# A change to a kernel

A Trainium2 kernel in Tile. Each change is traced through the code before it is run; then its result is given, and at the end why.

## The inputs

From the reference program:

~~~python
D_MODEL = 1024
BATCH = 1
SEQ = 1024
DEPTH = 2
CHUNK = 64
Q_BLOCK = 128
EPS = 1e-6
D_FF = 4 * D_MODEL
A_HEADS = 4
A_DQK = 128
A_DV = D_MODEL // A_HEADS
B_HEADS = 8
B_NOPE = 128
B_ROPE = 64
B_VDIM = D_MODEL // B_HEADS
B_QLORA = 384
B_KVLORA = 256
ROPE_THETA = 10000.0
N_A = DEPTH // 2
N_B = DEPTH - N_A
A_PROJ = A_HEADS * (2 * A_DQK + A_DV) + D_MODEL + 2 * A_HEADS
kernel_name = "yoco_mlstm_mla_hybrid"
~~~

The reference program's inputs, by name, type and shape:

~~~text
x: float32 [1, 1024, 1024]
c: float32 [1, 1024]
positions: int32 [1, 1024]
mod_w: float32 [2, 1024, 6144]
mod_b: float32 [2, 6144]
norm_g: float32 [2, 4, 1024]
ffn_w1: float32 [2, 1024, 4096]
ffn_w2: float32 [2, 4096, 1024]
a_w_in: float32 [1, 1024, 3080]
a_b_gates: float32 [1, 8]
a_head_norm: float32 [1, 4, 256]
a_w_out: float32 [1, 1024, 1024]
b_w_qa: float32 [1, 1024, 384]
b_q_norm: float32 [1, 384]
b_w_qb: float32 [1, 384, 1536]
b_w_o: float32 [1, 1024, 1024]
kv_mod_w: float32 [1024, 2048]
kv_mod_b: float32 [2048]
kv_norm: float32 [1024]
w_dkv: float32 [1024, 320]
kv_lora_norm: float32 [256]
w_ukv: float32 [256, 2048]
~~~

## The kernel

This version passes the check below. Parts that the changes do not touch are left out, as marked.

~~~python
from collections import deque
from contextlib import ExitStack
import numpy as np
import concourse.bass as bass
import concourse.tile as tile
from concourse import mybir
from concourse.masks import make_identity
F32 = mybir.dt.float32
F32R = mybir.dt.float32r
BF16 = mybir.dt.bfloat16
I32 = mybir.dt.int32
AF = mybir.ActivationFunctionType
ALU = mybir.AluOpType
AX = mybir.AxisListType
PSUM = bass.MemoryType.PSUM
DRAM = bass.MemoryType.DRAM
D = 1024
SEQ = 1024
P = 128
NT = SEQ // P
KD = D // P
DFF = 4096
NF = DFF // P
FG = 4
AH = 4
ADV = 256
BH = 8
NOPE = 128
ROPE = 64
QL = 384
KVL = 256
EPS = 1e-6
NEG = -1e30
UW = 1032
NU = 52
TC_ARGS = dict(schedule_with_timeline_sim=True)
RSQRT_MAGIC = float(0x5F3759DF - 2**22 - 2**31)
ROUND_MAGIC = 12582912.0
def _two_pi_pieces():
    rest, out = 2.0 * np.pi, []
    for bits in (9, 21, 33):
        c = np.floor(rest * 2.0**bits) / 2.0**bits if bits < 33 else float(np.float32(rest))
        out.append(float(c))
        rest -= c
    return out
def bcast(ap, n):
    return bass.AP(tensor=ap.tensor, offset=ap.offset, ap=[[0, P], [1, n]])
def finish(steps):
    while True:
        try:
            next(steps)
        except StopIteration as e:
            return e.value
class Trunk:
    def __init__(self, ctx, tc, out, T, stop=None, dbg=None):
        self.tc, self.nc, self.out, self.T = tc, tc.nc, out, T
        self.V, self.S, self.G, self.PE = tc.nc.vector, tc.nc.scalar, tc.nc.gpsimd, tc.nc.tensor
        self.dma = tc.nc.sync.dma_start
        e = ctx.enter_context
        self.cp = e(tc.tile_pool(name="const", bufs=1))
        self.up = e(tc.tile_pool(name="unit", bufs=NU))
        self.wp = e(tc.tile_pool(name="work", bufs=2))
        self.pp = e(tc.tile_pool(name="psum", bufs=1, space=PSUM))
        self.dp = e(tc.tile_pool(name="dram", bufs=1, space=DRAM))
        self.n = 0
        self.todo, self.loaded, self.ready = deque(), deque(), {}
        self.ahead, self.early = 2, 2
        self.stop, self.dbg = stop, dbg or {}
    def nm(self, s):
        self.n += 1
        return f"{s}_{self.n}"
    def U(self, s="u", dt=F32):
        return self.up.tile([P, UW], dt, tag="u", name=self.nm(s))
    def C(self, s, shape, dt=F32):
        return self.cp.tile(shape, dt, tag=s, name=s)
    def W(self, s, shape, dt=F32, bufs=None):
        return self.wp.tile(shape, dt, tag=s, name=self.nm(s), **({"bufs": bufs} if bufs else {}))
    def MM(self):
        return self.pp.tile([P, 1024], F32, tag="mm", name=self.nm("mm"), bufs=2)
    def SM(self):
        return self.pp.tile([P, 512], F32, tag="sm", name=self.nm("sm"), bufs=4)
    def split(self, hi, lo, src):
        self.S.copy(hi, src)
        self.V.tensor_tensor(out=lo, in0=src, in1=hi.bitcast(F32), op=ALU.subtract)
    def split_scaled(self, hi, lo, src):
        c = float(np.float32((NOPE + ROPE) ** -0.5))
        self.S.activation(hi, src, AF.Copy, scale=c)
        self.V.scalar_tensor_tensor(out=lo, in0=src, scalar=c, in1=hi.bitcast(F32), op0=ALU.mult, op1=ALU.subtract)
    def plan(self, key, parts, n, split=None):
        self.todo.append((key, parts, n, split))
    def _raw(self):
        key, parts, n, split = self.todo.popleft()
        raw = self.U("raw")
        for view, src in parts:
            self.dma(out=view(raw), in_=src)
        self.loaded.append((key, raw, n, split))
    def _split(self):
        if not self.loaded:
            self._raw()
        key, raw, n, split = self.loaded.popleft()
        hi, lo = self.U("whi", F32R), self.U("wlo", F32R)
        if split is None:
            self.split(hi[:, :n], lo[:, :n], raw[:, :n])
        else:
            split(hi, lo, raw)
        self.ready[key] = (hi, lo)
    def pump(self):
        while len(self.ready) < self.ahead and (self.todo or self.loaded):
            self._split()
        while len(self.loaded) < self.early and self.todo:
            self._raw()
    def take(self, key):
        while key not in self.ready:
            self._split()
        w = self.ready.pop(key)
        self.pump()
        return w
    def mm3(self, out, a, b, start, stop):
        mm = self.PE.matmul
        mm(out, a[0], b[0], start=start, stop=False)
        mm(out, a[0], b[1], start=False, stop=False)
        mm(out, a[1], b[0], start=False, stop=stop)
    def rsqrt(self, ssq, n, scale):
        V = self.V
        v, y, t = (self.W(f"rs{c}", [P, 4], bufs=8)[:, :n] for c in "vyt")
        V.tensor_scalar(out=v, in0=ssq, scalar1=0.5 * scale, scalar2=0.5 * EPS, op0=ALU.mult, op1=ALU.add)
        V.tensor_scalar(out=y.bitcast(I32), in0=v.bitcast(I32), scalar1=-0.5, scalar2=RSQRT_MAGIC, op0=ALU.mult, op1=ALU.add)
# ... lines 128 to 135 left out
    def rms(self, src, n, junk):
        ssq = self.W("ssq", [P, 1], bufs=8)
        self.S.activation(junk[:, :n], src, AF.Square, accum_out=ssq)
        return self.rsqrt(ssq, 1, 1.0 / n)
    def transposes(self, out, srcs):
        for j, s in enumerate(srcs):
            self.PE.transpose(out[: s.shape[-1], j * P : j * P + s.shape[0]], s, self.ident[: s.shape[0], : s.shape[0]])
    def consts(self):
        T, V, S, G, PE, dma = self.T, self.V, self.S, self.G, self.PE, self.dma
        rb = self.U("rows")
        rows = rb[:104, :P]
        dma(out=rows[96:104], in_=T["c"].rearrange("o (k p) -> (o k) p", p=P))
        dma(out=rows[0:64], in_=T["norm_g"].rearrange("l n (k p) -> (l n k) p", p=P))
        dma(out=rows[64:72], in_=T["kv_norm"].rearrange("(k p) -> k p", p=P))
        dma(out=rows[72:80], in_=T["a_head_norm"].rearrange("l h (k p) -> (l h k) p", p=P))
        dma(out=rows[80:96], in_=T["kv_mod_b"].rearrange("(k p) -> k p", p=P))
        brows = rb[:96, P : 2 * P]
        dma(out=brows, in_=T["mod_b"].rearrange("l (k p) -> (l k) p", p=P))
        self.ident = self.C("ident", [P, P])
        make_identity(self.nc, self.ident)
        self.ones = self.C("ones", [P, P])
        G.memset(self.ones, 1.0)
        cols = self.cols = self.C("cols", [P, 104])
        bcols = self.bcols = self.C("bcols", [P, 96])
        ps = self.SM()
        self.transposes(ps, [rows])
        V.tensor_copy(cols, ps[:, :104])
        ps = self.SM()
        self.transposes(ps, [brows])
        V.tensor_copy(bcols, ps[:, :96])
        self.cact = self.C("cact", [P, KD])
        S.activation(self.cact, cols[:, 96:104], AF.Sigmoid)
        V.tensor_tensor(out=self.cact, in0=self.cact, in1=cols[:, 96:104], op=ALU.mult)
        self.headg = cols[:, 72:80]
        self.mask = self.C("mask", [1, P + 64], BF16)
        G.memset(self.mask[:, :64], 1.0)
        G.memset(self.mask[:, 64:P], 0.0)
        G.memset(self.mask[:, P:], NEG)
        self.modcol = self.C("modcol", [P, 14, KD])
        self.modrows = self.dp.tile([14, KD, P], F32, name="modrows")
        self.kvg = self.C("kvg", [P, KVL])
        self.dma(out=self.kvg, in_=bcast(T["kv_lora_norm"], KVL))
        self.qg = self.C("qg", [P, QL])
        self.dma(out=self.qg, in_=bcast(T["b_q_norm"], QL))
    def normg(self, l, n):
        o = (l * 4 + n) * KD
        return self.cols[:, o : o + KD]
# ... lines 183 to 198 left out
        ps = self.SM()
# ... lines 200 to 202 left out
        self.V.tensor_tensor(out=col, in0=ps[:, :KD], in1=bcol, op=ALU.add)
# ... lines 204 to 207 left out
        ps = self.SM()
# ... lines 209 to 212 left out
    def layer_mod(self, l, j):
        kind = "bag"[j % 3]
        g = {1: 0, 2: 1, 4: 2, 5: 3}.get(j)
        o = (l * 6 + j) * KD
        return self.mod_row(
            l * 6 + j,
            self.T["mod_w"][l][:, j * D : (j + 1) * D],
            self.bcols[:, o : o + KD],
            kind,
            None if g is None else self.normg(l, g),
        )
    def kv_mod(self, j):
        return self.mod_row(
            12 + j,
            self.T["kv_mod_w"][:, j * D : (j + 1) * D],
            self.cols[:, 80 + j * KD : 88 + j * KD],
            "ba"[j],
            self.cols[:, 64:72],
        )
    def row(self, r):
        t = self.U("row")[:, :D]
        self.dma(out=t, in_=bcast(self.modrows[r], D))
        return t
    def modulated(self, x, a, b):
        h = self.U("h")[:, :D]
        r = self.rms(x, D, h)
        self.V.scalar_tensor_tensor(out=h, in0=x, scalar=r, in1=a, op0=ALU.mult, op1=ALU.mult)
        self.G.tensor_tensor(out=h, in0=h, in1=b, op=ALU.add)
        return h
    def hT_alloc(self):
        return [[None] * 4 for _ in range(2)]
    def hT_write(self, hT, tb, h):
        half, o = divmod(tb, 4)
        if hT[half][0] is None:
            hT[half] = [(self.U("hTh", F32R), self.U("hTl", F32R)) for _ in range(4)]
        for q in range(2):
            ps = self.SM()
            self.transposes(ps, [h[:, (4 * q + j) * P : (4 * q + j + 1) * P] for j in range(4)])
            for i in range(2):
                hi, lo = (
                    u[:, :1024].rearrange("p (k t) -> p k t", k=2)[:, :, o * P : (o + 1) * P] for u in hT[half][2 * q + i]
                )
                self.split(hi, lo, ps[:, i * 256 : (i + 1) * 256].rearrange("p (k t) -> p k t", k=2))
    @staticmethod
    def hT_half(hT, half, k):
        return tuple(u[:, (k % 2) * 512 : (k % 2) * 512 + 512] for u in hT[half][k // 2])
    @staticmethod
    def hT_tb(hT, tb, k):
        o = (k % 2) * 512 + (tb % 4) * P
        return tuple(u[:, o : o + P] for u in hT[tb // 4][k // 2])
    def tb_split(self, h):
        hi, lo = self.U("tbh", F32R), self.U("tbl", F32R)
        for q in range(2):
            ps = self.SM()
            self.transposes(ps, [h[:, (4 * q + j) * P : (4 * q + j + 1) * P] for j in range(4)])
            s = slice(q * 512, q * 512 + 512)
            self.split(hi[:, s], lo[:, s], ps)
        return hi, lo
    def proj_T(self, w, hT):
        ps = self.MM()
        for half in range(2):
            for k in range(KD):
                a = tuple(u[:, k * P : (k + 1) * P] for u in w)
                self.mm3(ps[:, half * 512 : half * 512 + 512], a, self.hT_half(hT, half, k), k == 0, k == KD - 1)
        return ps
    def plan_cols(self, key, src, c0):
        v = src[:, c0 : c0 + P].rearrange("(k p) c -> p k c", p=P)
        self.plan(key, [(lambda t: t[:, :D].rearrange("p (k c) -> p k c", k=KD), v)], D)
    def plan_rows(self, key, src, k):
        self.plan(key, [(lambda t: t[:, :D], src[k * P : (k + 1) * P, :])], D)
    def out_proj(self, aT, w):
        ps = self.MM()
        for dh in range(2):
            o = ps[:, dh * 512 : dh * 512 + 512]
            for k in range(KD):
                a = tuple(u[:, k * P : (k + 1) * P] for u in aT)
                self.mm3(o, a, tuple(u[:, dh * 512 : dh * 512 + 512] for u in w[k]), k == 0, k == KD - 1)
        return ps
    def residual(self, y, g, x):
        t = self.U("xn")[:, :D]
        r = self.rms(y, D, t)
        self.V.scalar_tensor_tensor(out=t, in0=y, scalar=r, in1=g, op0=ALU.mult, op1=ALU.mult)
        self.V.tensor_tensor(out=t, in0=t, in1=x, op=ALU.add)
        return t
    def load_x(self, src, tb):
        x = self.U("x")[:, :D]
        self.dma(out=x, in_=src[tb * P : (tb + 1) * P, :])
        return x
    def plan_mlp(self, l):
        w1, w2 = self.T["ffn_w1"][l], self.T["ffn_w2"][l]
        self.plan_cols(("up", l, 0), w1, 0)
        for fs in self.GROUPS:
            for f in fs:
                if f + 1 < NF:
                    self.plan_cols(("up", l, f + 1), w1, (f + 1) * P)
            for f in fs:
                self.plan_rows(("down", l, f), w2, f)
    GROUPS = [range(f, f + 2) for f in range(0, NF - 4, 2)] + [range(NF - 4, NF)]
    def mlp(self, l, hT, done, extra):
        y = [None] * NT
        us = {}
        def up(f):
            w = self.take(("up", l, f))
            ps = self.proj_T(w, hT)
            r = self.U("relu")[:, :D]
            self.S.activation(r, ps, AF.Relu)
            hi, lo = self.U("uh", F32R), self.U("ul", F32R)
            self.S.activation(hi[:, :D], r, AF.Square)
            self.V.tensor_tensor(out=r, in0=r, in1=r, op=ALU.mult)
            self.V.tensor_tensor(out=lo[:, :D], in0=r, in1=hi[:, :D].bitcast(F32), op=ALU.subtract)
            us[f] = (hi, lo)
        def down(fs):
            ws = {f: self.take(("down", l, f)) for f in fs}
            for tb in range(NT):
                ps = self.MM()
                for dh in range(2):
                    for f in fs:
                        a = tuple(u[:, tb * P : (tb + 1) * P] for u in us[f])
                        b = tuple(u[:, dh * 512 : dh * 512 + 512] for u in ws[f])
                        self.mm3(ps[:, dh * 512 : dh * 512 + 512], a, b, f == fs[0], f == fs[-1])
                if fs[0] == 0:
                    y[tb] = self.U("y")[:, :D]
                    self.S.copy(y[tb], ps)
                else:
                    self.V.tensor_tensor(out=y[tb], in0=y[tb], in1=ps, op=ALU.add)
                if fs[-1] == NF - 1:
                    done(tb, y[tb])
            for f in fs:
                del us[f]
        up(0)
        for fs in self.GROUPS:
            for f in fs:
                if f + 1 < NF:
                    up(f + 1)
                for _ in range(3):
                    next(extra, None)
            if fs[-1] == NF - 1:
                finish(extra)
                self.ahead, self.early = 0, 0
            down(fs)
    VP = 344
# ... lines 354 to 359 left out
                def view(lo, hi, n=n):
                    return lambda t: t[:, :n].rearrange("p (k c) -> p k c", c=self.VP)[:, :, lo:hi]
# ... lines 362 to 372 left out
    def layer_a(self):
        T, V, S, G, PE, dma = self.T, self.V, self.S, self.G, self.PE, self.dma
        x_in = T["x"].rearrange("o s d -> (o s) d")
        VP = self.VP
# ... lines 377 to 379 left out
        self.ahead, self.early = 0, 3
        self.pump()
        xs[1] = self.load_x(x_in, 1)
        hT = self.hT_alloc()
# ... lines 384 to 386 left out
        def proj_piece(w, tb):
            ps = self.SM()
            for k in range(KD):
                o = (k % 3) * VP
                b = tuple(u[:, o : o + VP] for u in w[k // 3])
                self.mm3(ps[:, :VP], self.hT_tb(hT, tb, k), b, k == 0, k == KD - 1)
            return ps
        def put_v(tb, v0, ps, c0, n):
            vv = vext[tb].rearrange("p (h e) -> p h e", h=AH)
            done = 0
            while done < n:
                h, e = divmod(v0 + done, ADV)
                m = min(n - done, ADV - e)
                S.copy(vv[:, h, e : e + m], ps[:, c0 + done : c0 + done + m])
                done += m
        def norm(tb):
            x = xs.pop(tb)
            if tb + 2 < NT:
                xs[tb + 2] = self.load_x(x_in, tb + 2)
            self.hT_write(hT, tb, self.modulated(x, arow, brow))
        def values(w, tb):
            ps = proj_piece(w, tb)
            V.tensor_copy(gi.rearrange("p (h c) -> p h c", c=NT)[:, :, tb], ps[:, 0:4])
            V.tensor_copy(gf.rearrange("p (h c) -> p h c", c=NT)[:, :, tb], ps[:, 4:8])
            vext[tb] = self.U("vext")
            vv = vext[tb].rearrange("p (h e) -> p h e", h=AH)
            G.memset(vv[:, :, 256:257], 1.0)
            G.memset(vv[:, :, 257:258], 0.0)
            put_v(tb, 0, ps, 8, VP - 8)
        self.ahead, self.early = 0, 0
        w = [self.take(("v", 0, g)) for g in range(3)]
        for tb in range(NT + 1):
# ... lines 419 to 432 left out
        self.ahead = 2
        def qk(c, scale):
            u = [None] * 4
            for h in range(AH):
                ps = self.proj_T(self.take((c, h)), hT)
                for j in range(4):
                    if h == 0:
                        u[j] = self.U("qk")
                    dst = u[j][:, : AH * 256].rearrange("p (h t) -> p h t", h=AH)[:, h]
                    S.activation(dst, ps[:, j * 256 : (j + 1) * 256], AF.Copy, scale=scale)
                for _ in range(2):
                    next(mods, None)
            return u
# ... lines 446 to 463 left out
        hT = self.hT_alloc()
        hn = {0: self.mlstm_chunk(0, q, k, vext, Cst)}
        w_out = [self.take(("wout", k)) for k in range(KD)]
        for tb in range(NT):
# ... lines 468 to 472 left out
    NORM_AFTER = {3: (0,), 4: (1, 2), 5: (3,), 6: (4, 5), 7: (6, 7)}
    def mixer_start(self, l, x_in, name):
        out = self.dp.tile([SEQ, D], F32, name=name)
        setattr(self, name, out)
        self.mix = (l, x_in, out, self.row(6 * l + 2), {0: self.load_x(x_in, 0)}, {}, {})
        self.ab2 = None
    def mixer_out(self, tb, y, hT):
        l, x_in, x_out, g1, xs, late, hs = self.mix
        self.mixer_flush(hT)
        if tb + 1 < NT:
            xs[tb + 1] = self.load_x(x_in, tb + 1)
        late[tb] = xn = self.residual(y, g1, xs.pop(tb))
        self.dma(out=x_out[tb * P : (tb + 1) * P, :], in_=xn)
        for t in self.NORM_AFTER.get(tb, ()):
            if t == 0:
                self.ab2 = self.row(6 * l + 4), self.row(6 * l + 3)
            hs[t] = self.modulated(late.pop(t), *self.ab2)
        if tb == NT - 1:
            self.mixer_flush(hT)
            del self.mix, self.ab2
    def mixer_flush(self, hT):
        hs = self.mix[-1]
        for t in list(hs):
            self.hT_write(hT, t, hs.pop(t))
    def first_mod(self):
        V, PE = self.V, self.PE
# ... lines 499 to 508 left out
        ps = self.MM()
# ... lines 510 to 525 left out
        ps = self.MM()
# ... lines 527 to 530 left out
    def gates(self, gi, gf):
        V, S, G, PE, dma = self.V, self.S, self.G, self.PE, self.dma
        pool = []
        def t(s, n=P, p=32):
            if not pool or pool[-1][1] + n > UW:
                pool.append([self.U("gate"), 0])
            u, o = pool[-1]
            pool[-1][1] += n
            return u[:p, o : o + n]
# ... lines 540 to 543 left out
        ps = self.SM()
        self.transposes(ps, [gi, gf])
        ig, f, e, s, z, p = t("ig"), t("f"), t("e"), t("s"), t("z"), t("p")
        V.tensor_scalar(out=ig, in0=ps[:32, 0:P], scalar1=bi, scalar2=None, op0=ALU.add)
        V.tensor_scalar(out=f, in0=ps[:32, P : 2 * P], scalar1=bf, scalar2=None, op0=ALU.add)
        S.activation(e, f, AF.Abs)
        S.activation(e, e, AF.Exp, scale=-1.0)
        V.tensor_scalar(out=s, in0=e, scalar1=2.0, scalar2=None, op0=ALU.add)
        V.reciprocal(out=s, in_=s)
        V.tensor_tensor(out=s, in0=s, in1=e, op=ALU.mult)
        V.tensor_tensor(out=z, in0=s, in1=s, op=ALU.mult)
        V.tensor_scalar(out=p, in0=z, scalar1=1.0 / 15, scalar2=None, op0=ALU.mult)
        for c in (13, 11, 9, 7, 5, 3):
            V.scalar_tensor_tensor(out=p, in0=p, scalar=1.0 / c, in1=z, op0=ALU.add, op1=ALU.mult)
        V.scalar_tensor_tensor(out=p, in0=p, scalar=1.0, in1=s, op0=ALU.add, op1=ALU.mult)
        V.tensor_scalar(out=f, in0=f, scalar1=0.0, scalar2=None, op0=ALU.min)
        V.scalar_tensor_tensor(out=f, in0=p, scalar=-2.0, in1=f, op0=ALU.mult, op1=ALU.add)
# ... lines 561 to 563 left out
        V.tensor_tensor(out=a, in0=ig, in1=b, op=ALU.subtract)
# ... lines 565 to 567 left out
        V.tensor_tensor(out=gm, in0=mx[:, P - 1 : P], in1=bl, op=ALU.add)
        ps = self.SM()
# ... lines 570 to 582 left out
        ps = self.SM()
# ... lines 584 to 589 left out
        V.tensor_scalar(out=nb, in0=mx, scalar1=mp, scalar2=-1.0, op0=ALU.max, op1=ALU.mult)
        S.activation(w, nb, AF.Exp, bias=mp)
        V.tensor_tensor(out=em, in0=nb, in1=b, op=ALU.subtract)
        S.activation(em, em, AF.Exp)
        db, dec = t("db", 1), t("dec", 1)
        V.tensor_tensor(out=db, in0=bl, in1=mc[:, 0:1], op=ALU.subtract)
        S.activation(wk, a, AF.Exp, bias=db)
        S.activation(dec, db, AF.Exp, bias=mp)
        self.grow = self.dp.tile([2, 32, P], F32, name="grow")
        dma(out=self.grow[0], in_=nb)
        dma(out=self.grow[1], in_=w)
        ps = self.SM()
# ... lines 602 to 604 left out
        V.tensor_scalar(out=diag, in0=self.ident[:32, :32], scalar1=dec, scalar2=None, op0=ALU.mult)
# ... lines 606 to 608 left out
    def load_nw(self, c):
        nw = self.U("nw")[:, :1024].rearrange("p (w h t) -> p w h t", w=2, h=AH)
        for j in range(2):
            src = self.grow
            ap = [[0, P], [NT * P, AH], [1, P]]
            self.dma(out=nw[:, j], in_=bass.AP(tensor=src.tensor, offset=src.offset + (j * 32 + c) * P, ap=ap))
        self.nw[c] = nw
    def mlstm_chunk(self, c, q, k, vext, Cst):
        V, S, G, PE = self.V, self.S, self.G, self.PE
# ... lines 618 to 627 left out
        G.affine_select(out=nw[:, 0], in_=nw[:, 0], pattern=[[0, AH], [1, P]], compare_op=ALU.is_ge, fill=NEG, base=0, channel_multiplier=-1)
# ... lines 629 to 632 left out
        ps = self.SM().rearrange("p (h t) -> p h t", h=AH)
        for h in range(AH):
            PE.matmul(ps[:, h], ks[:, h], qs[:, h], start=True, stop=True)
        V.tensor_tensor(out=pt, in0=pt, in1=ps, op=ALU.mult)
# ... lines 637 to 660 left out
        V.tensor_tensor(out=dd, in0=dd, in1=ge, op=ALU.max)
        V.reciprocal(out=r1, in_=dd)
# ... lines 663 to 666 left out
        V.tensor_tensor(out=r1, in0=r1, in1=r2, op=ALU.mult)
        V.tensor_tensor(out=hn, in0=num[:, :, :ADV], in1=r1.unsqueeze(2).to_broadcast([P, AH, ADV]), op=ALU.mult)
        return hn.rearrange("p h e -> p (h e)")
    def gate_split(self, tb, hn, sg):
        hi, lo, gt = self.U("aTh", F32R), self.U("aTl", F32R), self.U("gt")
        for qd in range(2):
            ps = self.SM()
            self.transposes(ps, [hn[:, (4 * qd + j) * P : (4 * qd + j + 1) * P] for j in range(4)])
            g = sg[qd][tb // 2][:, :1024].rearrange("p (j t) -> p j t", j=4)[:, :, (tb % 2) * P : (tb % 2) * P + P]
            s = slice(qd * 512, qd * 512 + 512)
            t = gt[:, s].rearrange("p (j t) -> p j t", j=4)
            self.V.tensor_tensor(out=t, in0=ps.rearrange("p (j t) -> p j t", j=4), in1=g, op=ALU.mult)
            self.split(hi[:, s], lo[:, s], gt[:, s])
        return hi, lo
    def rope_tables(self):
        T, V, S, G, PE = self.T, self.V, self.S, self.G, self.PE
# ... lines 683 to 686 left out
        ps = self.SM()
# ... lines 688 to 695 left out
        for tb in range(NT):
# ... lines 697 to 699 left out
        def rounded(dst, scale):
            V.tensor_scalar(out=dst, in0=r, scalar1=scale, scalar2=ROUND_MAGIC, op0=ALU.mult, op1=ALU.add)
            V.tensor_scalar(out=dst, in0=dst, scalar1=-ROUND_MAGIC, scalar2=None, op0=ALU.add)
        def take(n, c):
            V.scalar_tensor_tensor(
                out=r.rearrange("p a b -> p (a b)"), in0=n.rearrange("p a b -> p (a b)"), scalar=-c, in1=r.rearrange("p a b -> p (a b)"),
                op0=ALU.mult, op1=ALU.add,
            )
# ... lines 708 to 715 left out
        V.tensor_scalar(out=r, in0=r, scalar1=3.1415925, scalar2=-3.1415925, op0=ALU.min, op1=ALU.max)
        half = self.C("halfpi", [P, 1])
# ... lines 718 to 721 left out
    def rope(self, dst, src, tb, nh, tmp):
        V = self.V
        x = src.rearrange("p h (s i) -> p h s i", s=2)
        shape = [P, nh, 2, 32]
        c, s = (t[:, tb].unsqueeze(1).unsqueeze(1).to_broadcast(shape) for t in (self.cos, self.sin))
        a, b = (tmp[:, j * nh * 64 : (j + 1) * nh * 64].rearrange("p (h s i) -> p h s i", h=nh, s=2) for j in range(2))
        V.tensor_tensor(out=a, in0=x, in1=c, op=ALU.mult)
        V.tensor_tensor(out=b, in0=x, in1=s, op=ALU.mult)
        V.tensor_tensor(out=dst[:, :, 0, 0:32], in0=a[:, :, 0], in1=b[:, :, 1], op=ALU.subtract)
        V.tensor_tensor(out=dst[:, :, 0, 32:64], in0=b[:, :, 0], in1=a[:, :, 1], op=ALU.add)
        self.G.tensor_copy(dst[:, :, 1], dst[:, :, 0])
    def plan_latent(self):
        T, V, S, PE = self.T, self.V, self.S, self.PE
        m = self.modcol
        self.lb = {}
        def plan(name, src, n, kg, a, b, o):
            for k0 in range(0, KD, kg):
                nk = min(kg, KD - k0)
                def split(hi, lo, raw, k0=k0, nk=nk):
                    if not self.lb:
                        self.lb["bias"] = self.U("lbias")
                    if k0 == 0:
                        self.lb[name] = self.SM()
                    ps = self.lb[name]
                    sh = self.U("sh")
                    for i in range(nk):
                        k, s = k0 + i, slice(i * n, (i + 1) * n)
                        S.activation(hi[:, s], raw[:, s], AF.Copy, scale=a[:, k : k + 1])
                        V.scalar_tensor_tensor(
                            out=lo[:, s], in0=raw[:, s], scalar=a[:, k : k + 1], in1=hi[:, s].bitcast(F32), op0=ALU.mult, op1=ALU.subtract
                        )
                        r = sh[:, i * P : (i + 1) * P]
                        V.tensor_scalar(out=r, in0=self.ones, scalar1=b[:, k : k + 1], scalar2=None, op0=ALU.mult)
                        PE.matmul(ps[:, :n], r, raw[:, s], start=k == 0, stop=k == KD - 1)
                    if k0 + nk == KD:
                        S.copy(self.lb["bias"][:, o : o + n], ps[:, :n])
                v = src[k0 * P : (k0 + nk) * P, :].rearrange("(k p) c -> p k c", p=P)
                view = lambda t, nk=nk: t[:, : nk * n].rearrange("p (k c) -> p k c", k=nk)
                self.plan((name, k0 // kg), [(view, v)], nk * n, split)
        n = KVL + ROPE
        plan("dkv", T["w_dkv"], n, 3, m[:, 13], m[:, 12], 0)
        plan("qa", T["b_w_qa"][0], QL, 2, m[:, 7], m[:, 6], n)
    def latent_in(self, x):
        t = self.U("lat")
        return t, self.rms(x, D, t[:, :D]), self.tb_split(x)
    def latent_mix(self, t, r, h):
        n = KVL + ROPE
        u = self.U("lat")
        for dst, w, n, kg, o in ((t, self.wdkv, n, 3, 0), (u, self.wqa, QL, 2, n)):
            ps = self.SM()
            for k in range(KD):
                c = (k % kg) * n
                a = tuple(v[:, k * P : (k + 1) * P] for v in h)
                self.mm3(ps[:, :n], a, tuple(v[:, c : c + n] for v in w[k // kg]), k == 0, k == KD - 1)
            self.V.scalar_tensor_tensor(out=dst[:, :n], in0=ps[:, :n], scalar=r, in1=self.lb["bias"][:, o : o + n], op0=ALU.mult, op1=ALU.add)
        return t, u
    def latent_norm(self, tb, t, u):
        V = self.V
        n = KVL + ROPE
        rk = self.rms(t[:, :KVL], KVL, t[:, 512 : 512 + KVL])
        V.scalar_tensor_tensor(out=t[:, 512 : 512 + KVL], in0=t[:, :KVL], scalar=rk, in1=self.kvg, op0=ALU.mult, op1=ALU.mult)
        kr = t[:, 768 : 768 + P]
        self.rope(kr.rearrange("p (h d i) -> p h d i", h=1, d=2), t[:, KVL:n].rearrange("p (h i) -> p h i", h=1), tb, 1, u[:, 900:1028])
        rq = self.rms(u[:, :QL], QL, u[:, 512 : 512 + QL])
        V.scalar_tensor_tensor(out=u[:, 512 : 512 + QL], in0=u[:, :QL], scalar=rq, in1=self.qg, op0=ALU.mult, op1=ALU.mult)
        return t, u
    def latent_out(self, tb, t, u):
        V, S = self.V, self.S
        pt = self.SM()
        self.transposes(pt, [t[:, 512 + j * P : 512 + (j + 1) * P] for j in range(3)])
        half, o = divmod(tb, 4)
        if tb == 0:
            self.krh, self.krs = self.U("krh", F32R), self.U("krs", F32R)
            self.ckvT = [None, None]
        if o == 0:
            self.ckvT[half] = (self.U("ckvh", F32R), self.U("ckvl", F32R))
        hi, lo = (w[:, :1024].rearrange("p (k t) -> p k t", k=2)[:, :, o * P : (o + 1) * P] for w in self.ckvT[half])
        self.split(hi, lo, pt[:, :256].rearrange("p (k t) -> p k t", k=2))
        s = slice(tb * P, (tb + 1) * P)
        kp = pt[:, 256:384]
        S.copy(self.krh[:, s], kp)
        S.copy(self.krs[0:64, s], kp[0:64])
        V.tensor_tensor(out=self.krs[64:128, s], in0=kp[64:128], in1=self.krh[64:128, s].bitcast(F32), op=ALU.subtract)
        pt = self.SM()
        self.transposes(pt, [u[:, 512 + j * P : 512 + (j + 1) * P] for j in range(3)])
        if tb == 0:
            self.qaT = [(self.U("qah", F32R), self.U("qal", F32R)) for _ in range(3)]
        for k in range(3):
            self.split(self.qaT[k][0][:, s], self.qaT[k][1][:, s], pt[:, k * P : (k + 1) * P])
    def plan_b(self):
        T = self.T
        wq = T["b_w_qb"][0].rearrange("(k p) (h c) -> p k h c", p=P, h=BH)
        def rope_cols(g):
            parts = [
                (lambda t, k=k: t[:, k * 256 : (k + 1) * 256].rearrange("p (h c) -> p h c", h=4), wq[:, k, 4 * g : 4 * g + 4, NOPE:])
                for k in range(3)
            ]
            self.plan(("qr", g), parts, 768)
        rope_cols(0)
        wkv = T["w_ukv"].rearrange("(k p) (h c) -> p k h c", p=P, h=BH)
        def head_cols(h):
            parts = [(lambda t, k=k: t[:, k * P : (k + 1) * P], wkv[:, k, h, :NOPE]) for k in range(2)]
            parts += [(lambda t, k=k: t[:, 256 + k * P : 384 + k * P], wq[:, k, h, :NOPE]) for k in range(3)]
            self.plan(("qk", h), parts, 640)
        for hp in range(BH // 2):
# ... lines 827 to 830 left out
            ]
            self.plan(("val", hp), parts, 512)
            if hp == 2:
                rope_cols(1)
            head_cols(2 * hp + 1)
        for k in range(KD):
            self.plan_rows(("wo", k), T["b_w_o"][0], k)
    def q_rope(self, g, tp, w):
        S, V = self.S, self.V
        def project(tb):
            ps = self.SM()[:, :256]
            for k in range(3):
                a = tuple(u[:, tb * P : (tb + 1) * P] for u in self.qaT[k])
                self.mm3(ps, a, tuple(u[:, k * 256 : (k + 1) * 256] for u in w), k == 0, k == 2)
            qd = self.U("qd")[:, :1024]
            self.rope(qd[:, :512].rearrange("p (h d i) -> p h d i", h=4, d=2), ps.rearrange("p (h i) -> p h i", h=4), tb, 4, qd[:, 512:])
            return qd
        def transpose(tb, qd):
            if tb % 2 == 0:
                self.qrh[g][tp] = self.U("qrh", F32R)
            if self.qrl[g][tp // 2] is None:
                self.qrl[g][tp // 2] = self.U("qrl", F32R)
            pt = self.SM()
            self.transposes(pt, [qd[:, j * P : (j + 1) * P] for j in range(4)])
            o = (tb % 2) * P
            hi = self.qrh[g][tp][:, :1024].rearrange("p (h t) -> p h t", h=4)[:, :, o : o + P]
            lo = self.qrl[g][tp // 2][:, (tp % 2) * 512 : (tp % 2) * 512 + 512].rearrange("p (h t) -> p h t", h=2)[:, :, o : o + P]
            src = pt.rearrange("p (h t) -> p h t", h=4)
            c = float(np.float32((NOPE + ROPE) ** -0.5))
            S.activation(hi, src, AF.Copy, scale=c)
            for r in range(2):
                rows, hs = slice(64 * r, 64 * r + 64), slice(2 * r, 2 * r + 2)
                V.scalar_tensor_tensor(
                    out=lo[rows], in0=src[rows, hs], scalar=c, in1=hi[rows, hs].bitcast(F32), op0=ALU.mult, op1=ALU.subtract
                )
        tbs = (2 * tp, 2 * tp + 1)
        qd = [project(tb) for tb in tbs]
        for tb, q in zip(tbs, qd):
            transpose(tb, q)
    def values_pair(self, hp):
        v = [None] * 2
        wu = self.take(("val", hp))
        for tp in range(NT // 2):
            ps = self.SM()
            for i in range(2):
                half, o = divmod(2 * tp + i, 4)
                for k in range(2):
                    a = tuple(u[:, k * 512 + o * P : k * 512 + (o + 1) * P] for u in self.ckvT[half])
                    b = tuple(u[:, k * 256 : (k + 1) * 256] for u in wu)
                    self.mm3(ps[:, i * 256 : (i + 1) * 256], a, b, k == 0, k == 1)
            if tp % 2 == 0:
                v[tp // 2] = self.U("vh", F32R), self.U("vl", F32R)
            s = slice((tp % 2) * 512, (tp % 2) * 512 + 512)
            self.split(v[tp // 2][0][:, s], v[tp // 2][1][:, s], ps)
        return v
    def head_proj(self, h):
        hp, i = divmod(h, 2)
        w = self.take(("qk", h))
        ps = self.MM()
        for half in range(2):
            for k in range(2):
                a = tuple(u[:, k * P : (k + 1) * P] for u in w)
                b = tuple(u[:, k * 512 : k * 512 + 512] for u in self.ckvT[half])
                self.mm3(ps[:, half * 512 : half * 512 + 512], a, b, k == 0, k == 1)
        kT = (self.U("kh", F32R), self.U("kl", F32R))
        self.split(kT[0][:, :1024], kT[1][:, :1024], ps)
        ps = self.MM()
        for half in range(2):
            for k in range(3):
                a = tuple(u[:, 256 + k * P : 384 + k * P] for u in w)
                b = tuple(u[:, half * 512 : half * 512 + 512] for u in self.qaT[k])
                self.mm3(ps[:, half * 512 : half * 512 + 512], a, b, k == 0, k == 2)
        qT = (self.U("qh", F32R), self.U("ql", F32R))
        self.split_scaled(qT[0][:, :1024], qT[1][:, :1024], ps)
        if i == 0:
            self.v = self.values_pair(hp)
        return qT, kT, self.v
    def attention(self):
        self.qrh, self.qrl = [[None] * 4 for _ in range(2)], [[None] * 2 for _ in range(2)]
        wr = self.take(("qr", 0))
        for tp in range(NT // 2):
            self.q_rope(0, tp, wr)
        OT = [[None] * 4 for _ in range(2)]
        heads = {0: self.head_proj(0)}
        def scores(h, tp):
            qT, kT, _ = heads[h]
            tbs = (2 * tp, 2 * tp + 1)
            if tp < 2:
                u = self.U("p")
                ps_ = [u[:, : tbs[1] * P], u[:, tbs[1] * P : (2 * tbs[1] + 1) * P]]
            else:
                ps_ = [self.U("p")[:, : (tb + 1) * P] for tb in tbs]
            for tb, p in zip(tbs, ps_):
                self.softmax_block(h, tb, qT, kT, p)
            return ps_
        def flip(h, tp, ps_):
            pT = [None] * ((2 * tp + 5) // 4)
            for tb, p in zip((2 * tp, 2 * tp + 1), ps_):
                for qd in range((tb + 4) // 4):
                    nj = min(4, tb + 1 - 4 * qd)
                    pt = self.SM()
                    self.transposes(pt, [p[:, (4 * qd + j) * P : (4 * qd + j + 1) * P] for j in range(nj)])
                    if pT[qd] is None:
                        if tp == 0:
                            u = self.U("pT", F32R)
                            pT[qd] = u[:, :512], u[:, 512:1024]
                        else:
                            pT[qd] = self.U("pTh", F32R)[:, :1024], self.U("pTl", F32R)[:, :1024]
                    hi, lo = (u.rearrange("p (j t) -> p j t", t=256)[:, :nj, (tb % 2) * P : (tb % 2) * P + P] for u in pT[qd])
                    self.split(hi, lo, pt[:, : nj * P].rearrange("p (j t) -> p j t", t=P))
            return pT
        def mix(h, tp, pT):
            v = heads[h][2]
            g, i = h // 4, h % 2
            ps = self.SM()
            for j in range(2 * tp + 2):
                o = (j % 4) * 256 + i * P
                a = tuple(u[:, o : o + P] for u in v[j // 4])
                t0 = P if j == 2 * tp + 1 else 0
                b = tuple(u[:, (j % 4) * 256 + t0 : (j % 4 + 1) * 256] for u in pT[j // 4])
                self.mm3(ps[:, t0:256], a, b, j == 0, j == 2 * tp + 1)
            if OT[g][tp] is None:
                OT[g][tp] = self.U("OT")
            self.S.copy(OT[g][tp][:, (h % 4) * 256 : (h % 4 + 1) * 256], ps[:, :256])
        queue = deque()
        for h in range(BH):
            if h == 3:
                wr = self.take(("qr", 1))
            for n, tp in enumerate((3, 0, 2, 1)):
                old = queue.popleft() if len(queue) == 2 else None
                if old:
                    pT = flip(*old)
                queue.append((h, tp, scores(h, tp)))
                if n == 2 and h + 1 < BH:
                    heads[h + 1] = self.head_proj(h + 1)
                if old:
                    mix(*old[:2], pT)
                if h == 3:
                    self.q_rope(1, tp, wr)
        while queue:
            old = queue.popleft()
            mix(*old[:2], flip(*old))
        return OT
    def softmax_block(self, h, tb, qT, kT, p):
        V, S, PE = self.V, self.S, self.PE
        n = (tb + 1) * P
        np_ = 1 if n <= 512 else 2
        w = n // np_
        ps = self.SM()[:, :n].unsqueeze(1) if np_ == 1 else self.MM().rearrange("p (a b) -> p a b", a=2)[:, :, :w]
        ts = slice(tb * P, (tb + 1) * P)
        o = (h % 4) * 256 + (tb % 2) * P
        g, tp, r = h // 4, tb // 2, 64 * ((h % 4) // 2)
        qrh = self.qrh[g][tp][:, o : o + P]
        o = (tp % 2) * 512 + (h % 2) * 256 + (tb % 2) * P
        qrl = self.qrl[g][tp // 2][r : r + 64, o : o + P]
        for i in range(np_):
            s = slice(i * w, (i + 1) * w)
            out = ps[:, i]
            a, b = tuple(u[:, ts] for u in qT), tuple(u[:, s] for u in kT)
            self.mm3(out, a, b, True, False)
            PE.matmul(out, qrh, self.krs[:, s], start=False, stop=False)
            PE.matmul(out, qrl, self.krh[r : r + 64, s], start=False, stop=i < np_ - 1)
        PE.matmul(ps[:, np_ - 1, w - 64 : w], self.mask[:, :P], self.mask[:, P : P + 64], start=False, stop=True)
        m, sm = self.W("smax", [P, 1], bufs=4), self.W("ssum", [P, 1], bufs=4)
        V.tensor_reduce(out=m, in_=ps, op=ALU.max, axis=AX.XY, negate=True)
        S.activation(p.rearrange("p (a b) -> p a b", a=np_), ps, AF.Exp, bias=m, accum_out=sm)
        V.reciprocal(out=sm, in_=sm)
        V.tensor_scalar(out=p, in0=p, scalar1=sm, scalar2=None, op0=ALU.mult)
    def layer_b_out(self, OT):
        hT = self.hT_alloc()
        self.mixer_start(1, self.x2, "x3")
        w_o = [self.take(("wo", k)) for k in range(KD)]
        def split(tb):
            aT = (self.U("oTh", F32R), self.U("oTl", F32R))
            for g in range(2):
                src = OT[g][tb // 2][:, :1024].rearrange("p (h t) -> p h t", h=4)[:, :, (tb % 2) * P : (tb % 2) * P + P]
                hi, lo = (u[:, g * 512 : (g + 1) * 512].rearrange("p (h t) -> p h t", h=4) for u in aT)
                self.split(hi, lo, src)
            return aT
        aT = split(0)
        for tb in range(NT):
            nxt = split(tb + 1) if tb + 1 < NT else None
            self.mixer_out(tb, self.out_proj(aT, w_o), hT)
            aT = nxt
        return hT
    def run(self):
        self.consts()
        hT = self.layer_a()
        if self.stop == "a":
            return
        self.plan_mlp(0)
        self.plan_latent()
        self.plan_b()
        self.plan_mlp(1)
        extra = (
            s
            for mod in [lambda j=j: self.layer_mod(1, j) for j in (0, 1)]
            + [lambda j=j: self.kv_mod(j) for j in (0, 1)]
            + [lambda j=j: self.layer_mod(1, j) for j in (2, 3, 4, 5)]
            for s in mod()
        )
        self.x2 = self.dp.tile([SEQ, D], F32, name="x2")
        st = {"mix": {}, "lat": {}, "x": {}}
        def later(tb, xn=None):
            if tb - 1 in st["mix"]:
                st["lat"][tb - 1] = self.latent_mix(*st["mix"].pop(tb - 1))
            if tb - 2 in st["lat"]:
                self.latent_out(tb - 2, *st["lat"].pop(tb - 2))
            if xn is not None:
                st["mix"][tb] = self.latent_in(xn)
            if tb - 1 in st["lat"]:
                self.latent_norm(tb - 1, *st["lat"][tb - 1])
        def done0(tb, y):
            if tb == 0:
                self.ahead, self.early = 0, 0
                st["g"] = self.row(5)
                st["x"][0] = self.load_x(self.x1, 0)
                self.wdkv = [self.take(("dkv", j)) for j in range(3)]
                self.wqa = [self.take(("qa", j)) for j in range(4)]
            if tb + 1 < NT:
                st["x"][tb + 1] = self.load_x(self.x1, tb + 1)
            xn = self.residual(y, st["g"], st["x"].pop(tb))
            self.dma(out=self.x2[tb * P : (tb + 1) * P, :], in_=xn)
            later(tb, xn)
        self.mlp(0, hT, done0, extra)
        later(NT)
        later(NT + 1)
        if self.stop == "f0":
            return
        del hT, self.wdkv, self.wqa, self.lb
        st.clear()
        OT = self.attention()
        self.ahead, self.early = 2, 2
        hT = self.layer_b_out(OT)
        if self.stop == "b":
            return
        outf = self.out.rearrange("o s d -> (o s) d")
        fin = {}
        def done1(tb, y):
            if tb == 0:
                fin["g"] = self.row(11)
                fin[0] = self.load_x(self.x3, 0)
            if tb + 1 < NT:
                fin[tb + 1] = self.load_x(self.x3, tb + 1)
            xn = self.residual(y, fin["g"], fin.pop(tb))
            self.dma(out=outf[tb * P : (tb + 1) * P, :], in_=xn)
        self.mlp(1, hT, done1, iter(()))
_INS = [
# ... lines 1079 to 1081 left out
def inv_freq():
    e = np.arange(0, ROPE, 2).astype(np.float32) / np.float32(ROPE)
    return (np.float64(10000.0) ** (-e.astype(np.float64))).astype(np.float32)
def kernel(**inputs):
# ... lines 1086 to 1089 left out
    for name in _INS + ["inv_freq"]:
        a = inv_freq() if name == "inv_freq" else np.ascontiguousarray(inputs[name])
        arrays[f"in_{name}_dram"] = a
        args[name] = nc.dram_tensor(f"in_{name}_dram", a.shape, mybir.dt.from_np(a.dtype), kind="ExternalInput").ap()
    out = nc.dram_tensor("out_0_dram", (1, SEQ, D), F32, kind="ExternalOutput").ap()
# ... lines 1095 to 1099 left out
~~~

## The check

Each version is built for the chip and then run in the instruction-level simulator with its race detector on. The run must end, and the outputs must be finite and agree with the reference within bounds. A version can fail by a data race, a semaphore race, a deadlock, NaN or inf, wrong values, a read of memory that it has not written, or a refusal by the build. The simulator fills memory that was never written with NaN and refuses most reads of bytes that still belong to an earlier tile. Tile gives a tile its slot at its first write; tiles of one tag take their slots in the order in which the code first writes them, while other ready work may be reordered; a deadlock over slots is found when the kernel is built.

## Change 1, to the kernel above

~~~diff
--- before.py
+++ after.py
@@ -288,11 +288,11 @@
                 a = tuple(u[:, k * P : (k + 1) * P] for u in aT)
                 self.mm3(o, a, tuple(u[:, dh * 512 : dh * 512 + 512] for u in w[k]), k == 0, k == KD - 1)
         return ps
-    def residual(self, y, g, x):
+    def residual(self, y, g, x, add=None):
         t = self.U("xn")[:, :D]
         r = self.rms(y, D, t)
         self.V.scalar_tensor_tensor(out=t, in0=y, scalar=r, in1=g, op0=ALU.mult, op1=ALU.mult)
-        self.V.tensor_tensor(out=t, in0=t, in1=x, op=ALU.add)
+        (add or self.V).tensor_tensor(out=t, in0=t, in1=x, op=ALU.add)
         return t
     def load_x(self, src, tb):
         x = self.U("x")[:, :D]
@@ -307,7 +307,7 @@
                     self.plan_cols(("up", l, f + 1), w1, (f + 1) * P)
             for f in fs:
                 self.plan_rows(("down", l, f), w2, f)
-    GROUPS = [range(f, f + 2) for f in range(0, NF - 4, 2)] + [range(NF - 4, NF)]
+    GROUPS = [range(f, f + 2) for f in range(0, NF - 6, 2)] + [range(NF - 6, NF)]
     def mlp(self, l, hT, done, extra):
         y = [None] * NT
         us = {}
@@ -767,6 +767,7 @@
     def latent_mix(self, t, r, h):
         n = KVL + ROPE
         u = self.U("lat")
+        yield t, u
         for dst, w, n, kg, o in ((t, self.wdkv, n, 3, 0), (u, self.wqa, QL, 2, n)):
             ps = self.SM()
             for k in range(KD):
@@ -774,7 +775,7 @@
                 a = tuple(v[:, k * P : (k + 1) * P] for v in h)
                 self.mm3(ps[:, :n], a, tuple(v[:, c : c + n] for v in w[k // kg]), k == 0, k == KD - 1)
             self.V.scalar_tensor_tensor(out=dst[:, :n], in0=ps[:, :n], scalar=r, in1=self.lb["bias"][:, o : o + n], op0=ALU.mult, op1=ALU.add)
-        return t, u
+            yield
     def latent_norm(self, tb, t, u):
         V = self.V
         n = KVL + ROPE
@@ -865,24 +866,21 @@
                 )
         tbs = (2 * tp, 2 * tp + 1)
         qd = [project(tb) for tb in tbs]
+        yield
         for tb, q in zip(tbs, qd):
             transpose(tb, q)
-    def values_pair(self, hp):
-        v = [None] * 2
-        wu = self.take(("val", hp))
-        for tp in range(NT // 2):
+    def values_pair(self, w, half):
+        v = self.v[half] = self.U("vh", F32R), self.U("vl", F32R)
+        for i in range(2):
             ps = self.SM()
-            for i in range(2):
-                half, o = divmod(2 * tp + i, 4)
+            for j in range(2):
+                o = 2 * i + j
                 for k in range(2):
                     a = tuple(u[:, k * 512 + o * P : k * 512 + (o + 1) * P] for u in self.ckvT[half])
-                    b = tuple(u[:, k * 256 : (k + 1) * 256] for u in wu)
-                    self.mm3(ps[:, i * 256 : (i + 1) * 256], a, b, k == 0, k == 1)
-            if tp % 2 == 0:
-                v[tp // 2] = self.U("vh", F32R), self.U("vl", F32R)
-            s = slice((tp % 2) * 512, (tp % 2) * 512 + 512)
-            self.split(v[tp // 2][0][:, s], v[tp // 2][1][:, s], ps)
-        return v
+                    b = tuple(u[:, k * 256 : (k + 1) * 256] for u in w)
+                    self.mm3(ps[:, j * 256 : (j + 1) * 256], a, b, k == 0, k == 1)
+            s = slice(i * 512, i * 512 + 512)
+            self.split(v[0][:, s], v[1][:, s], ps)
     def head_proj(self, h):
         hp, i = divmod(h, 2)
         w = self.take(("qk", h))
@@ -894,6 +892,7 @@
                 self.mm3(ps[:, half * 512 : half * 512 + 512], a, b, k == 0, k == 1)
         kT = (self.U("kh", F32R), self.U("kl", F32R))
         self.split(kT[0][:, :1024], kT[1][:, :1024], ps)
+        yield
         ps = self.MM()
         for half in range(2):
             for k in range(3):
@@ -902,16 +901,32 @@
                 self.mm3(ps[:, half * 512 : half * 512 + 512], a, b, k == 0, k == 2)
         qT = (self.U("qh", F32R), self.U("ql", F32R))
         self.split_scaled(qT[0][:, :1024], qT[1][:, :1024], ps)
+        yield
         if i == 0:
-            self.v = self.values_pair(hp)
+            self.v = [None] * 2
+            w = self.take(("val", hp))
+            for half in range(2):
+                self.values_pair(w, half)
+                yield
         return qT, kT, self.v
-    def attention(self):
+    def attention(self, later):
+        self.ahead, self.early = 0, 0
+        self.pump()
         self.qrh, self.qrl = [[None] * 4 for _ in range(2)], [[None] * 2 for _ in range(2)]
         wr = self.take(("qr", 0))
-        for tp in range(NT // 2):
-            self.q_rope(0, tp, wr)
         OT = [[None] * 4 for _ in range(2)]
-        heads = {0: self.head_proj(0)}
+        steps = [self.q_rope(0, tp, wr) for tp in range(NT // 2)]
+        later(NT)
+        next(steps[0])
+        later(NT + 1)
+        finish(steps[0]), next(steps[1])
+        finish(steps[1]), next(steps[2])
+        later(NT + 2)
+        finish(steps[2])
+        head = self.head_proj(0)
+        next(head), next(steps[3]), next(head), next(head)
+        heads = {0: finish(head)}
+        finish(steps[3])
         def scores(h, tp):
             qT, kT, _ = heads[h]
             tbs = (2 * tp, 2 * tp + 1)
@@ -957,16 +972,19 @@
             if h == 3:
                 wr = self.take(("qr", 1))
             for n, tp in enumerate((3, 0, 2, 1)):
+                if h == BH - 1:
+                    self.ahead, self.early = 2 * n + 2, 2
+                    self.pump()
                 old = queue.popleft() if len(queue) == 2 else None
                 if old:
                     pT = flip(*old)
                 queue.append((h, tp, scores(h, tp)))
                 if n == 2 and h + 1 < BH:
-                    heads[h + 1] = self.head_proj(h + 1)
+                    heads[h + 1] = finish(self.head_proj(h + 1))
                 if old:
                     mix(*old[:2], pT)
                 if h == 3:
-                    self.q_rope(1, tp, wr)
+                    finish(self.q_rope(1, tp, wr))
         while queue:
             old = queue.popleft()
             mix(*old[:2], flip(*old))
@@ -1030,16 +1048,20 @@
             for s in mod()
         )
         self.x2 = self.dp.tile([SEQ, D], F32, name="x2")
-        st = {"mix": {}, "lat": {}, "x": {}}
+        st = {"xn": None, "mix": {}, "lat": {}, "x": {}}
         def later(tb, xn=None):
-            if tb - 1 in st["mix"]:
-                st["lat"][tb - 1] = self.latent_mix(*st["mix"].pop(tb - 1))
-            if tb - 2 in st["lat"]:
-                self.latent_out(tb - 2, *st["lat"].pop(tb - 2))
-            if xn is not None:
-                st["mix"][tb] = self.latent_in(xn)
-            if tb - 1 in st["lat"]:
-                self.latent_norm(tb - 1, *st["lat"][tb - 1])
+            steps = self.latent_mix(*st["mix"].pop(tb - 2)) if tb - 2 in st["mix"] else iter(())
+            st["lat"][tb - 2] = next(steps, None)
+            next(steps, None)
+            if st["xn"] is not None:
+                st["mix"][tb - 1] = self.latent_in(st["xn"])
+            st["xn"] = xn
+            next(steps, None)
+            last = st["lat"].pop(tb - 3, None)
+            if last:
+                self.latent_out(tb - 3, *last)
+            if st["lat"][tb - 2]:
+                self.latent_norm(tb - 2, *st["lat"][tb - 2])
         def done0(tb, y):
             if tb == 0:
                 self.ahead, self.early = 0, 0
@@ -1049,18 +1071,14 @@
                 self.wqa = [self.take(("qa", j)) for j in range(4)]
             if tb + 1 < NT:
                 st["x"][tb + 1] = self.load_x(self.x1, tb + 1)
-            xn = self.residual(y, st["g"], st["x"].pop(tb))
+            xn = self.residual(y, st["g"], st["x"].pop(tb), self.G)
             self.dma(out=self.x2[tb * P : (tb + 1) * P, :], in_=xn)
             later(tb, xn)
         self.mlp(0, hT, done0, extra)
-        later(NT)
-        later(NT + 1)
-        if self.stop == "f0":
-            return
-        del hT, self.wdkv, self.wqa, self.lb
+        del hT
+        OT = self.attention(later)
+        del self.wdkv, self.wqa, self.lb
         st.clear()
-        OT = self.attention()
-        self.ahead, self.early = 2, 2
         hT = self.layer_b_out(OT)
         if self.stop == "b":
             return
~~~

### Trace

1. The diff, hunk by hunk.
- `residual`: the last add may run on `self.G`.
- `GROUPS`: thirteen pairs, then `range(26, 32)`, six wide instead of four.
- `latent_mix`: a generator, yielding (t, u), then once per projection (tag "sm").
- `q_rope`: yields between projections and transposes.
- `values_pair`: per half, writes `self.v[half]`.
- `head_proj`: a generator; `attention(later)`: starts with `later(NT)` to `later(NT + 2)` interleaved.
- Head 7 sets `self.ahead, self.early = 2 * n + 2, 2` and pumps (tag "u", 52 slots).
- `later`: one stage deeper. `done0` passes `self.G`.
- `run`: the tail calls and `self.ahead, self.early = 2, 2` after attention are gone.

2. Is the add on `self.G` legal? `t` and `x` are both SBUF unit tiles. The Trainium skill's PSUM page bars GpSimd from PSUM, and neither operand is there. Each Q7 core works on its own 16 partitions, and the producers run on other engines, so Tile places the waits. Legal.

3. Does `GROUPS` cover every f once? `range(0, 26, 2)` gives 0..25 and the last gives 26..31. Start and stop use `fs[0]` and `fs[-1]`, and plan and take follow the same list. In `mlp(0)`, at up(31) with ahead 2, ready holds down 26 and 27, and loaded holds 28 and 29, so no latent weight is split before `finish(extra)`.

4. Slots at the end of `mlp(0)`: y 8, us 12, ws 12, dkv 6, qa 8, bias 1, row 1, plus x, xn and latent tiles. This can pass 52 around tb 2. Are us and ws stuck there? The `down` matmuls for later tb need only the "mm" ring and the y tiles already allocated; `V.tensor_tensor(out=y[tb], in0=y[tb], in1=ps...)` frees the ring. They are other ready work, so 24 slots come free. No cycle.

5. `later` by hand. tb=0: stores xn0; `lat[-2]` is None. tb=1: `mix[0] = latent_in(xn0)`. tb=2: first `next` returns (t, u), second does dkv, `latent_in(xn1)`, third does qa, then `latent_norm(0)`. tb=3: mix 1, out 0, norm 1. tb=7: mix 5, out 4, norm 5. later(8): mix 6, latent_in(xn7), out 5, norm 6. later(9): mix 7, out 6, norm 7. later(10): steps empty, out 7, `lat[8]` None. Every block is handled once. The scalar r spans four rms calls against `bufs=8`.

6. Does `attention` read early? steps[0] projects blocks 0 and 1, steps[1] 2 and 3, steps[2] 4 and 5; block 5 of qaT is written in later(8). `head_proj(0)` and steps[3] come after later(10), so ckvT, krh and qaT are complete. Three `next(head)` calls finish kT, qT and value half 0, and `finish(head)` writes half 1 and returns the tuple. No "sm" or "mm" tile is left unread at a yield.

7. `values_pair`: o = 2*i + j equals the old block within the half, and the output slice is i*512. Same bytes.

8. The head 7 pumps. All qk, val and qr weights are taken, so todo starts at ("wo", 0). At n=3, ahead is 8: ready 8 pairs = 16 slots, loaded 2. Other live tiles: krh/krs 2, qrh/qrl 6, OT 8, heads 8 = 24, making 42; softmax and transposed tiles add about 5. It fits in 52.

9. What is `ahead` afterwards? The line resetting it to 2 is deleted, `layer_b_out` sets nothing, and `mlp` only sets it at its end. So it stays 8. `take` does `w = self.ready.pop(key)` then `self.pump()`. Each of the eight ("wo", k) takes splits one more entry: up 0, up 1, up 2, down 0, down 1, up 3, up 4, down 2; raw tiles of down 3 and up 5 are loaded. After `w_o` is built: w_o 16, ready 16, loaded 2 = 34. The last 18 wait for `mlp(1)`, which needs all of hT.

10. Count `layer_b_out` by hard holds, meaning tiles whose last reader depends on a later "u" allocation. The g1 row is 1.
- After tb=0: OT[.][0] is read, OT 6, x1, xn0: 34+1+6+1+1 = 43, plus aT.
- After tb=2: OT 4, x3, late 3: 43.
- tb=3: x4, late 0..3, OT 4: 44. `self.ab2` adds 2 rows; `modulated(late.pop(0))` leaves h0 in place of xn0: 46.
- tb=4: `split(5)` reads the last of OT[.][2], so OT is 2. Held: 34 + g1 1 + OT 2 + x4 1 + xn1..3 3 + ab2 2 + h0 1 = 44. aT5 is counted free, since out_proj(5) can use the second "mm" buffer.

11. `mixer_out(4, ...)` first calls `mixer_flush`, and `hT_write(hT, 0, h0)` allocates four pairs, 8 tiles: 52, exactly full. After the transposes h0 goes: 51. `xs[tb + 1] = self.load_x(x_in, tb + 1)` takes x5: 52. Then `residual` does `t = self.U("xn")`, first written by the Square in `rms`: a 53rd slot.

12. Can any slot come free otherwise? w_o: out_proj(6) and (7) need aT tiles first written after xn4. OT[.][3]: read by split(6), whose outputs come after xn4. x4: read only by the add into xn4. x5, g1, ab2: later residuals and norms. xn1..3: their `modulated` writes a U("h") that comes later in the tag order. hT half 0 and the 18 prefetched tiles: read in `mlp(1)`. Nothing is freeable, so xn4 waits on tiles that wait on it. With ahead 2, ready would hold 4 slots instead of 16 and the demand would be 41.

13. Is the tag order a way out? Tiles of one tag are first written in code order, so the hT and x5 writes precede xn4, and split(6) cannot overtake it. Freeing aT5 was already granted.

14. The remaining place, `mlp(1)` with ahead 8, comes to at most 52 in the places counted: hT 16, y 8, prefetched 18, ws 4, us 6 at a pair's `down`. It comes after the cycle anyway. Lines 827 to 830 of `plan_b` and `mod_row` are left out and do not enter the count.

15. Weighing: the generators, indices and engine move hold up. The leftover `ahead = 8` pins 12 extra unit slots through `layer_b_out`, and block 4's residual needs a 53rd of 52. Forecast: a slot deadlock found at build.

Verdict before the run: it deadlocks (chance of passing: 9 in 100).

### Result

The version deadlocked.

~~~text
DeadlockException: Deadlock detected!
Tile xn_2216_13631 (needed by I-13633, InstActivation from kernel.py::138) is waiting for a slot of tag 'u' of pool 'unit' (bufs=52); all of that tag's slots are held by OT_1553_10305, OT_1876_11981, hTh_2205_13603, hTh_2207_13605, hTh_2209_13607, hTh_2211_13609, hTl_2206_13604, hTl_2208_13606, hTl_2210_13608, hTl_2212_13610, raw_2153_13218, raw_2156_13224, row_2131_13174, row_2195_13528, row_2196_13530, whi_2035_12766, whi_2038_12772, whi_2059_12865, whi_2061_12869, whi_2077_12933, whi_2079_12937, whi_2100_13040, whi_2102_13044, whi_2133_13178, whi_2136_13184, whi_2139_13190, whi_2142_13196,  [cut]
If the tiles on a line above must be live at the same time, raise bufs= for their tag or give some of them another tag.
  line 1113, in kernel: with tile.TileContext(nc, **TC_ARGS) as tc, ExitStack() as ctx:
~~~

## Trying a fix

Steps 9 to 12 found it: the tile refused is `xn_2216` of tag 'u', whose 52 slots include eight hT tiles, `hTh_2205` to `hTl_2212`, and the loaded `raw_2153` and `raw_2156`; the message is cut. The repair resets `ahead` after `attention`, keeping head 7's prefetch.

~~~diff
--- before.py
+++ after.py
@@ -1080,4 +1080,5 @@
         del self.wdkv, self.wqa, self.lb
         st.clear()
+        self.ahead, self.early = 2, 2
         hT = self.layer_b_out(OT)
         if self.stop == "b":
~~~

The eight ("wo", k) pairs are still prepared in head 7. With `ahead` at 2, the takes leave two ready pairs and two raw tiles, 6 slots instead of 18, so block 4 needs 41 of 52. `mlp(1)` also runs at 2: its six-wide end holds hT 16, y 8, us 12, the weight 2, ready 4, loaded 2 and relu 1, 45. A later fault that the deadlock hid, such as wrong values from the generators, is the remaining risk. Chance of passing: 90 in 100.

The patched version passed the check.

The run confirms that depth 2 clears the deadlock and that no second fault shows in the check; it does not prove the counts 41 and 45, and the patched version was not run on a chip. The patch cures the fault for the check. It gives up the deeper prefetch of `mlp(1)` weights during `layer_b_out`; the end of `attention` could take the same line.

## Why change 1 failed

The rule is the one stated with the check: tiles of one tag are first written in code order, so a tile waits for good when every holder's last read needs that tile itself or one of the tag that is first written after it. Before the change, `self.ahead, self.early = 2, 2` after `attention` raised the depth from the 0, 0 left by `mlp(0)`. With head 7's pump added, the same line would have lowered 8 to 2, and the change deleted it.

On a chip. The build stops while the instructions are being ordered, so no program exists and nothing reaches a chip.

The trace in hindsight. The forecast of a slot deadlock was right, and steps 9 to 12 decided it. The count runs 34 after `w_o`, 44 before the flush at tb=4, 52 with hT, 51 once h0 goes, 52 with x5, and xn4 as the 53rd. h0 and aT5 are not among the 52. Step 12's demand of 41 at depth 2 recounts as 53 - 12; the patched version passes at that depth, which agrees with the figure without measuring it. Step 14's estimate for `mlp(1)` at depth 8 was never run, since the patched version enters it at 2. Step 8's "about 5" is a rough figure that decides nothing. Step 3's loaded 28 and 29 need an `early` of 2 in `mlp(0)`, while the last printed setting before it is 0; left-out lines of `layer_a` could change it, and step 3's conclusion holds with either value.

To carry over. When a change leaves a prefetch depth higher for a later phase, follow the depth through every later `take` and add the prefetched tiles to the slots held at that phase's fullest point. If the sum passes `bufs`, look for a holder whose last read needs neither the waiting tile nor one first written after it.
